# A change to a kernel

A Trainium2 kernel in Tile for eight cores. Each change is traced through the code before it is run; then its result is given, and at the end why.

## The inputs

From the reference program:

~~~python
D_MODEL = 1024
BATCH = 1
SEQ = 512
DEPTH = 1
CHUNK = 64
HEAD_DIM = 64
A_HEADS = 4
IDX_HEADS = 4
IDX_DIM = 64
TOPK_MAX = 256
A_QBLOCK = 64
B_HEADS = 4
B_PREV_CHUNKS = 8
B_REL_PAST = 256
B_REL_FUTURE = CHUNK - 1
B_REL_SIZE = B_REL_PAST + B_REL_FUTURE + 1
C_HEADS = 4
C_KV_HEADS = 2
WINDOW = 128
C_PREV_CHUNKS = WINDOW // CHUNK - 1
D_HEADS = 4
SB_QBLOCK = 128
T5_BUCKETS = 32
T5_MAX_DIST = 128
T5_HEADS = A_HEADS + C_HEADS
N_BRANCH = 4
BRANCH_WIDTH = 4 * HEAD_DIM
D_FF = -(-(8 * D_MODEL) // (3 * 256)) * 256
ALPHA = (2 * DEPTH) ** 0.25
BETA = (8 * DEPTH) ** -0.25
LN_EPS = 1e-5
NEG_INF = -1e30
IN_WIDTH = sum(IN_SIZES)
kernel_name = 'hybrid_chunk_streaming_block'
_drawn_inputs = setup_float32
def setup_float32(seed: int = 0) -> dict:
    key = jax.random.key(0)
    ks = jax.random.split(key, 14)
    def nrm(k, shape, scale):
        return jax.random.normal(k, shape, jnp.float32) * scale
    return {
        'x': nrm(ks[0], (BATCH, SEQ, D_MODEL), 1.0),
        'w_in': nrm(ks[1], (DEPTH, D_MODEL, IN_WIDTH), D_MODEL ** -0.5),
        'rel_bias_b': nrm(ks[2], (DEPTH, B_REL_SIZE, B_HEADS), 0.5),
        'sinks_c': nrm(ks[3], (DEPTH, C_HEADS), 1.0),
        'w_branch': nrm(ks[4], (DEPTH, N_BRANCH, BRANCH_WIDTH, D_MODEL), BETA * BRANCH_WIDTH ** -0.5),
        'w_out': nrm(ks[5], (DEPTH, D_MODEL, D_MODEL), BETA * D_MODEL ** -0.5),
        'ln_mix_g': 1.0 + nrm(ks[6], (DEPTH, D_MODEL), 0.02),
        'ln_mix_b': nrm(ks[7], (DEPTH, D_MODEL), 0.02),
        'w_ffn_in': nrm(ks[8], (DEPTH, D_MODEL, 2 * D_FF), D_MODEL ** -0.5),
        'w_ffn_out': nrm(ks[9], (DEPTH, D_FF, D_MODEL), BETA * D_FF ** -0.5),
        'ln_ffn_g': 1.0 + nrm(ks[10], (DEPTH, D_MODEL), 0.02),
        'ln_ffn_b': nrm(ks[11], (DEPTH, D_MODEL), 0.02),
        't5_table': nrm(ks[12], (T5_BUCKETS, T5_HEADS), 0.5),
    }
def setup_float32(seed=0):
    import zlib
    import numpy as np
    out = dict(_drawn_inputs(seed))
    spreads = {}
    factors = {'rel_bias_b': 5.977,
     'sinks_c': 22.656,
     'ln_mix_b': 2.751,
     'ln_ffn_g': 8.556,
     'ln_ffn_b': 8.278,
     't5_table': 3.354}
    for name, (base, spread) in spreads.items():
        noise = np.random.default_rng([zlib.crc32(name.encode()), seed]).standard_normal(out[name].shape)
        drawn = base * np.exp(spread * noise) if base else spread * noise
        out[name] = jnp.asarray(drawn.astype(out[name].dtype))
    for name, factor in factors.items():
        out[name] = (out[name] * factor).astype(out[name].dtype)
    return out
def setup_inputs():
    return {k: jnp.asarray(v).astype(jnp.bfloat16) for k, v in setup_float32(0).items()}
~~~

## The kernel

This version passes the check below.

~~~python
import math
import numpy as np
import ml_dtypes
from concourse.libnrt import PhysicalAddress, get_dma_mask_from_physical, logical_to_physical_core_id
from concourse import mybir
import concourse.bass as bass
from concourse.masks import make_identity
from concourse.kernels.custom_comms.mesh import (
    tile_mesh_allgather_device,
    tile_mesh_alltoall_device,
)
BF = mybir.dt.bfloat16
F = mybir.dt.float32
AF = mybir.ActivationFunctionType
OP = mybir.AluOpType
AX = mybir.AxisListType
ET = mybir.EngineType
G = [list(range(8))]
ALPHA = 2 ** 0.25
EPS = 1e-5
NEG = -1e30
ALLC = ("core_a", "core_b", "hbm")
N_ARMS = 512
def input_shard_spec():
    return {
        "x": (None, ALLC, None),
        "w_ffn_out": (None, ALLC, None),
    }
def _bucket(rel):
    n = np.abs(rel)
    large = 8 + (np.log(np.maximum(n, 1).astype(np.float32) / np.float32(8))
                 / np.float32(math.log(16.0)) * np.float32(8)).astype(np.int32)
    large = np.minimum(large, 15)
    return np.where(rel > 0, 16, 0) + np.where(n < 8, n, large)
def _gather_route(arm):
    rank = arm.logical % 8
    phys = [logical_to_physical_core_id(arm.logical - rank + r, arm.node_id_4, trn_type="TRN2") for r in range(8)]
    assert phys[rank] == arm.pa.phys
    root = PhysicalAddress.from_phys(phys[0], node_id=arm.node_id_4)
    return rank, phys, root, [get_dma_mask_from_physical(p, phys[0]) for p in phys]
def _tables():
    u = np.arange(1024)
    sel5 = np.zeros((32, 1024), np.float32)
    sel5[_bucket(np.clip(u - 511, -511, 511)), u] = 1
    k = np.arange(512)
    adm = np.zeros((8, 512), np.float32)
    cm = np.zeros((8, 128), np.float32)
    md = np.zeros((8, 128, 4, 64), np.float32)
    p = np.arange(128)
    for c in range(8):
        adm[c] = np.where(k < 64 * (c + 1), 0.0, NEG)
        for kt in range(4):
            md[c, :, kt, :] = np.where((kt * 128 + p)[:, None] < 64 * c + np.arange(64)[None, :], 0.0, NEG)
    cm[0, :64] = NEG
    sq = np.zeros((8, 128, 4, 64), np.float32)
    for c in range(8):
        for t in range(64):
            sq[c, 64 * (c % 2) + t, c // 2, t] = 0.125
    cst = np.zeros((5, 128, 128), np.float32)
    q = p % 64
    same = (q[:, None] == q[None, :])
    lo, hi = p < 64, p >= 64
    cst[0] = -1.0 * (p[:, None] >= p[None, :])
    cst[1] = same * lo[:, None] * NEG
    cst[2] = same * hi[:, None] * NEG
    cst[3] = same
    cst[4] = same & ~(lo[:, None] & hi[None, :])
    b = lambda a: np.ascontiguousarray(a.astype(ml_dtypes.bfloat16))
    return dict(sel5=b(sel5), adm=b(adm), cm=b(cm), md=b(md.reshape(8, 128, 256)), sq=b(sq.reshape(8, 128, 256)), cst=b(cst.transpose(1, 0, 2)))
def kernel(tc, ins, outs):
    nc = tc.nc
    x, w_in, wbr, wout = ins["x"], ins["w_in"], ins["w_branch"], ins["w_out"]
    wfi, wfo = ins["w_ffn_in"], ins["w_ffn_out"]
    out = outs[0]
    T = {n: nc.inline_tensor(a, name="tb_" + n) for n, a in _tables().items()}
    spid = nc.sync.partition_id()
    gpid = nc.gpsimd.partition_id()
    dma = nc.sync.dma_start
    mm, act, V_, P_, S_ = nc.tensor.matmul, nc.scalar.activation, nc.vector, nc.gpsimd, nc.scalar
    with tc.sbuf_pool(name="sb", bufs=1) as sb, tc.psum_pool(name="ps", bufs=8) as pp, \
            tc.tile_pool(name="dr", bufs=1, space=bass.MemoryType.DRAM) as dr, \
            tc.manual_schedule(engines={ET.PE, ET.Activation, ET.DVE, ET.Pool, ET.SP}):
        share = dict(og0="al0", og1="al1", x1_0="xT0", x1_1="xT1", zp="wg", sg0="rel", t2="th0", t1="th1")
        def st(shape, dt, name):
            return sb.tile(shape, dt, name=name, tag=share.get(name, name))
        def pt(shape, name, dt=F):
            return pp.tile(shape, dt, name=name, tag="ps")
        def wcols(t, c0, n):
            return t[0, :, bass.ds(c0, n)].rearrange("(k p) c -> p k c", p=128)
        def dep(a, b):
            tc.add_manual_dep(a.ins if hasattr(a, "ins") else a, (b.ins if hasattr(b, "ins") else b).name,
                              mybir.DependencyInfo(mybir.DependencyClass.Sync, mybir.DependencyReason.DATA), reason="dma order")
        class Exchange:
            def __init__(self, stream, shared):
                self.cm = tc.collective(replica_groups=G, shared_outs=shared, sems=len(shared), stream=stream)
                self.cc, self.i, self.n = self.cm.__enter__(), 0, len(shared)
            def send(self, o, i, rearrange=None):
                sem = self.cc.sems[self.i]
                pat = dict(rearrange=rearrange) if rearrange else dict(repeat="R p f -> S p R f")
                inc = self.cc.remote_dma_broadcast_einops(o, i, remote_sem=sem, **pat)
                self.cc.wait_inc(sem, inc, acquire=[o])
                self.i += 1
                if self.i == self.n:
                    self.cm.__exit__(None, None, None)
        wz = st([128, 512], BF, "wz")
        V_.memset(wz[:], 0.0)
        xc = st([128, 512], BF, "xc")
        for h in range(2):
            dma(out=xc[64 * h:64 * h + 64, :], in_=x[0, :, 512 * h:512 * h + 512])
        adma = nc.scalar.dma_start
        apid = nc.scalar.partition_id()
        wik = st([128, 8, 68], BF, "wik")
        dma(out=wik[:], in_=w_in[0, :, 1024:1092].rearrange("(k p) c -> p k c", p=128))
        wiq = st([128, 8, 256], BF, "wiq")
        dma(out=wiq[:], in_=w_in[0, :, 768:1024].rearrange("(k p) c -> p k c", p=128))
        adm2 = st([128, 256], BF, "adm2")
        for j in range(2):
            adma(out=adm2[64 * j:64 * j + 64, :],
                in_=T["adm"][bass.ds(apid, 1), 256 * j:256 * j + 256].broadcast_to([64, 256]))
        nc.scalar.preload_act_table_set("exp_and_others")
        sel5 = st([32, 1024], BF, "sel5")
        adma(out=sel5[:], in_=T["sel5"][:, :])
        t5 = st([32, 8], BF, "t5")
        adma(out=t5[:], in_=ins["t5_table"][:, :])
        rb = st([64, 5, 4], BF, "rb")
        adma(out=rb[:], in_=ins["rel_bias_b"][0, :, :].rearrange("(k p) c -> p k c", p=64))
        off4 = spid * 128 + 256 + 836 * ((spid + 6) // 8) + 512 * (spid // 4) + 256 * ((spid + 2) // 8)
        w4 = st([128, 8, 256], BF, "w4")
        def load_w4(hf):
            for g in range(2):
                i_ = dma(out=w4[:, 4 * hf:4 * hf + 4, 128 * g:128 * g + 128],
                         in_=w_in[0, 512 * hf:512 * hf + 512, bass.ds(off4 + 256 * g, 128)].rearrange("(k p) c -> p k c", p=128))
                if hf == 0 and g == 0:
                    dep(i_, i_ikc)
        xT = [st([128, 8, 4, 64], BF, f"xT{h}") for h in range(2)]
        xTf = [t[:].rearrange("p r k t -> p r (k t)") for t in xT]
        ikT = st([128, 8, 64], BF, "ikT")
        ident = st([128, 128], BF, "ident")
        make_identity(nc, ident[:])
        ex1 = Exchange("e1", [xTf[0], ikT[:], xTf[1]])
        iqz = st([128, 4, 64], BF, "iqz")
        P_.memset(iqz[:], 0.0)
        flip = st([128, 128], BF, "flip")
        P_.memset(flip[:], 0.0)
        P_.affine_select(out=flip[0:64, 0:64], in_=flip[0:64, 0:64], compare_op=OP.not_equal, fill=1.0, base=-63,
                         pattern=[[1, 64]], channel_multiplier=1)
        def warm(n, nm):
            p = pt([128, 512], "pwarm" + nm)
            for i in range(n):
                mm(p[:], lhsT=wz[:, 0:128], rhs=wz[:], start=True, stop=True)
        warm(4, "0")
        xcT = st([128, 8, 64], BF, "xcT")
        p = pt([128, 4, 2, 64], "pxT", BF)
        for k in range(4):
            nc.tensor.transpose(p[:, k, :, :].rearrange("p h t -> p (h t)"), xc[:, 128 * k:128 * k + 128], ident[:])
        V_.tensor_copy(xcT[:].rearrange("p (h k) t -> p k h t", h=2), p[:])
        V_.tensor_copy(flip[64:128, 64:128], flip[0:64, 0:64])
        ex1.send(xTf[0], xcT[:, 0:4, :].rearrange("p k t -> p (k t)"))
        pik = pt([128, 64], "pik")
        for k in range(8):
            for j in range(2):
                mm(pik[64 * j:64 * j + 64, :], lhsT=wik[:, k, 0:64], rhs=xcT[:, k, :], start=(k == 0), stop=(k == 7))
        ikc = st([128, 64], BF, "ikc")
        i_ikc = V_.tensor_copy(ikc[:], pik[:])
        ex1.send(ikT[:], ikc[:])
        ex1.send(xTf[1], xcT[:, 4:8, :].rearrange("p k t -> p (k t)"))
        al = [st([128, 8, 512], BF, f"al{m}") for m in range(2)]
        qr = st([96, 8, 64], BF, "qr")
        gT = st([128, 4, 8, 64], BF, "gT")
        gTx = gT[:].rearrange("p i (h m) t -> p (i h) m t", h=2)
        ex2 = Exchange("e2", [al[0][:], qr[:], al[1][:], gTx])
        admz = st([128, 512], BF, "admz")
        cmz = st([128, 128], BF, "cmz")
        ones = st([128, 128], BF, "ones")
        nones = st([128, 128], BF, "nones")
        ones1k = st([128, 128], BF, "ones1k")
        epst = st([128, 3], F, "epst")
        qz = {b: st([128, 2, 128], BF, "qz" + b) for b in "ABCD"}
        P_.memset(admz[:], 0.0)
        P_.memset(cmz[:], 0.0)
        P_.memset(nones[:], -1.0)
        P_.memset(ones[:], 1.0)
        P_.memset(ones1k[:], 1.0 / 1024)
        P_.memset(epst[:], 0.0)
        P_.memset(epst[:, 1:2], EPS)
        for b in "DBCA":
            P_.memset(qz[b][:], 0.0)
        d1 = st([128, 128], BF, "d1")
        d2 = st([128, 128], BF, "d2")
        a_hi = float(np.float32(ml_dtypes.bfloat16(ALPHA)))
        a_lo = float(np.float32(ml_dtypes.bfloat16(ALPHA - a_hi)))
        P_.tensor_scalar(out=d1[:], in0=ident[:], scalar1=a_hi, scalar2=None, op0=OP.mult)
        P_.tensor_scalar(out=d2[:], in0=ident[:], scalar1=a_lo, scalar2=None, op0=OP.mult)
        warm(3, "00")
        piq = pt([128, 2, 64], "piq")
        for m in range(2):
            for k in range(8):
                mm(piq[:, m, :], lhsT=wiq[:, k, 128 * m:128 * m + 128], rhs=xcT[:, k, :], start=(k == 0), stop=(k == 7))
        for h2 in range(2):
            V_.tensor_copy(iqz[64 * h2:64 * h2 + 64, h2::2, :], piq[64 * h2:64 * h2 + 64, :, :])
        piw = pt([128, 4], "piw")
        for j in range(2):
            for k in range(8):
                mm(piw[64 * j:64 * j + 64, :], lhsT=xcT[:, k, :], rhs=wik[:, k, 64:68], start=(k == 0), stop=(k == 7))
        iw = st([128, 4], F, "iw")
        V_.tensor_copy(iw[:], piw[:])
        rel = st([128, 4, 256], F, "rel")
        S = st([128, 256], F, "S")
        for h in range(4):
            ps = pt([128, 256], f"psc{h}")
            for j in range(2):
                mm(ps[64 * j:64 * j + 64, :], lhsT=iqz[:, h, :], rhs=ikT[:, 4 * j:4 * j + 4, :], start=True, stop=True)
            act(out=rel[:, h, :], in_=ps[:], func=AF.Relu)
        for h in range(4):
            V_.scalar_tensor_tensor(out=S[:], in0=rel[:, h, :], scalar=iw[:, h:h + 1],
                                    in1=(adm2[:] if h == 0 else S[:]), op0=OP.mult, op1=OP.add)
        L = st([128, 128], F, "L")
        W = st([128, 256], F, "W")
        def topk(lo, hi):
            for it in range(lo, hi):
                V_.max(out=L[:, 8 * it:8 * it + 8], in_=(S if it == 0 else W)[:])
                if it < 15:
                    V_.match_replace(out=W[:], in_to_replace=L[:, 8 * it:8 * it + 8],
                                     in_values=(S if it == 0 else W)[:], imm_value=-3e38)
        ext5 = st([8, 1024], BF, "ext5")
        extb = st([4, 1024], BF, "extb")
        pe5 = [pt([8, 512], f"pe5{h}") for h in range(2)]
        for h in range(2):
            mm(pe5[h][:], lhsT=t5[:], rhs=sel5[:, 512 * h:512 * h + 512], start=True, stop=True)
        peb = pt([4, 320], "peb")
        for k in range(5):
            mm(peb[:, 256 - 64 * k:320 - 64 * k], lhsT=rb[:, k, :], rhs=flip[0:64, 0:64], start=True, stop=True)
        S_.copy(extb[:, 255:575], peb[:])
        S_.copy(ext5[:, 0:512], pe5[0][:])
        S_.copy(ext5[:, 512:1024], pe5[1][:])
        P_.tensor_copy(extb[:, 0:255], extb[:, 255:256].broadcast_to([4, 255]))
        P_.tensor_copy(extb[:, 575:1024], extb[:, 574:575].broadcast_to([4, 449]))
        wq = st([128, 8, 96], BF, "wq")
        load_w4(0)
        load_w4(1)
        for i, c0 in enumerate((0, 1092, 1860)):
            dma(out=wq[:, :, 32 * i:32 * i + 32], in_=wcols(w_in, spid * 32 + c0, 32))
        mneg = st([128, 4, 64], BF, "mneg")
        selq = st([128, 4, 64], BF, "selq")
        dma(out=selq[:], in_=T["sq"][bass.ds(spid, 1), :, :].rearrange("o p (k q) -> p (o k) q", k=4))
        dma(out=mneg[:], in_=T["md"][bass.ds(spid, 1), :, :].rearrange("o p (k q) -> p (o k) q", k=4))
        wg = st([128, 8, 512], BF, "wg")
        def load_wg(hf):
            return dma(out=wg[:, :, 256 * hf:256 * hf + 256], in_=wcols(w_in, spid * 512 + (3140 + 256 * hf), 256))
        load_wg(0)
        wb = st([128, 4, 2, 1024], BF, "wb")
        def load_wb(i):
            return dma(out=wb[:, i, :, :], in_=wbr[0, i, :, :].rearrange("(k p) c -> p k c", p=128))
        d5 = dr.tile([8, 1024], BF, name="d5")
        db = dr.tile([4, 1024], BF, name="db")
        dma(out=d5[:], in_=ext5[:])
        dma(out=db[:], in_=extb[:])
        dma(out=admz[0:1, :], in_=T["adm"][bass.ds(spid, 1), :])
        biA = st([128, 2, 512], BF, "biA")
        biB = st([128, 2, 512], BF, "biB")
        biC = st([128, 2, 128], BF, "biC")
        def load_bias(t, d, r0, u0, n):
            for h2 in range(2):
                a = d[r0 + h2:r0 + h2 + 1, u0:u0 + 8] if u0 is not None else d[r0 + h2:r0 + h2 + 1, bass.ds(448 - spid * 64, 8)]
                dma(out=t[64 * h2:64 * h2 + 64, :, :], in_=bass.AP(a.tensor, a.offset, [[1, 64], [2048, 2], [1, n]]))
        load_bias(biB, db, 0, None, 512)
        load_bias(biC, d5, 4, 384, 128)
        load_bias(biA, d5, 0, None, 512)
        dma(out=cmz[0:1, :], in_=T["cm"][bass.ds(spid, 1), :])
        load_wg(1)
        snk = st([128, 2], BF, "snk")
        for h2 in range(2):
            dma(out=snk[64 * h2:64 * h2 + 64, :], in_=ins["sinks_c"][0:1, h2::2].broadcast_to([64, 2]))
        cst = st([128, 5, 128], BF, "cst")
        dma(out=cst[:], in_=T["cst"][:, :, :])
        ntri, ndup, m1, m2 = cst[:, 0, :], [cst[:, 1, :], cst[:, 2, :]], cst[:, 3, :], cst[:, 4, :]
        topk(0, 15)
        lnb = st([128, 4, 512], BF, "lnb")
        def load_ln(i):
            n = ("ln_mix_g", "ln_mix_b", "ln_ffn_g", "ln_ffn_b")[i]
            for h in range(2):
                dma(out=lnb[64 * h:64 * h + 64, i, :], in_=ins[n][0:1, 512 * h:512 * h + 512].broadcast_to([64, 512]))
        warm(2, "1")
        blk = [st([128, 512], BF, f"blk{m}") for m in range(2)]
        pb = [pt([128, 512], f"p4_{m}") for m in range(2)]
        for h in range(2):
            for k4 in range(4):
                k = 4 * h + k4
                mm(pb[0][:], lhsT=w4[:, k, 0:128], rhs=xT[h][:, :, k4, :], start=(k == 0), stop=(k == 7))
            for kt in range(4):
                for k4 in range(4):
                    k = 4 * h + k4
                    for j in range(2):
                        mm(pb[1][64 * j:64 * j + 64, 128 * kt:128 * kt + 128], lhsT=xT[h][:, 2 * kt + j, k4, :],
                           rhs=w4[:, k, 128:256], start=(k == 0 and kt == 0), stop=(k == 7 and kt == 3))
        S_.copy(blk[0][:], pb[0][:])
        ex2.send(al[0][:], blk[0][:])
        i_b1 = S_.copy(blk[1][:], pb[1][:])
        pq = pt([96, 512], "pqq")
        for k in range(8):
            mm(pq[:], lhsT=wq[:, k, :], rhs=xT[k // 4][:, :, k % 4, :], start=(k == 0), stop=(k == 7))
        qs = st([96, 512], BF, "qs")
        S_.mul(qs[:], pq[:], 0.125)
        ex2.send(qr[:], qs[:].rearrange("p (s t) -> p s t", s=8), "R p S t -> S p R t")
        ex2.send(al[1][:], blk[1][:])
        i_ = load_wb(3)
        dep(i_, i_b1)
        for i in (1, 2, 0):
            load_wb(i)
        alf = [t[:].rearrange("p r t -> p (r t)") for t in al]
        def qz_D():
            p = pt([128, 2, 64], "pqD")
            for pr in range(2):
                for kt in range(4):
                    mm(p[:, pr, :], lhsT=al[1][:, 4 + pr, 128 * kt:128 * kt + 128], rhs=selq[:, kt, :],
                       start=(pr == 0 and kt == 0), stop=(pr == 1 and kt == 3))
            for h2 in range(2):
                S_.copy(qz["D"][64 * h2:64 * h2 + 64, :, 64 * h2:64 * h2 + 64], p[64 * h2:64 * h2 + 64, :, :])
        def qz_(b):
            bi = "ABC".index(b)
            for h2 in range(2):
                for hf in range(2):
                    r0 = 64 * h2 + 32 * hf
                    P_.tensor_copy(qz[b][r0:r0 + 32, :, 64 * h2:64 * h2 + 64], qr[32 * bi:32 * bi + 32, 2 * h2 + hf::4, :])
        kC = st([128, 2, 128], BF, "kC")
        vCT = st([128, 128], BF, "vCT")
        for kv in range(2):
            for h2 in range(2):
                P_.tensor_copy(kC[64 * h2:64 * h2 + 64, kv, :], alf[0][64 * kv:64 * kv + 64, bass.ds(gpid * 64 + (4 * 512 - 64), 128)])
        P_.tensor_copy(vCT[:], alf[0][:, bass.ds(gpid * 64 + (5 * 512 - 64), 128)])
        qz_("B")
        qz_("C")
        qz_("A")
        half = st([128, 128], F, "half")
        P_.tensor_scalar(out=half[:], in0=m1, scalar1=0.5, scalar2=None, op0=OP.mult)
        sgn = st([128, 1], F, "sgn")
        P_.memset(sgn[0:64, :], 1.0)
        P_.memset(sgn[64:128, :], -1.0)
        gt4 = st([128, 4, 512], BF, "gt4")
        th = [st([128, 512], F, f"th{i}") for i in range(2)]
        pg = {}
        def gate_mm(m, k0=0, k1=8):
            if k0 == 0:
                pg[m] = pt([128, 512], f"pg{m}")
            for k in range(k0, k1):
                mm(pg[m][:], lhsT=wg[:, k, 128 * m:128 * m + 128], rhs=xT[k // 4][:, :, k % 4, :], start=(k == 0), stop=(k == 7))
        def gate_act(m):
            act(out=th[m % 2][:], in_=pg[m][:], func=AF.Tanh, scale=0.5)
            if m < 2:
                return act(out=gt4[:, m, :], in_=th[m % 2][:], func=AF.Copy, scale=0.5, bias=0.5)
        def gate_fin(m, eng):
            return eng.tensor_scalar(out=gt4[:, m, :], in0=th[m % 2][:], scalar1=0.5, scalar2=0.5, op0=OP.mult, op1=OP.add)
        oT = st([128, 4, 2, 64], BF, "oT")
        sp = [st([128, 4, 128], BF, f"sp{pr}") for pr in range(2)]
        aT = [st([128, 4, 128], BF, f"aT{pr}") for pr in range(2)]
        pD, plB, plA, pZ = {}, {}, {}, {}
        def d_z0(pr, nm, stop):
            p = pt([128, 4, 128], f"{nm}{pr}")
            mm(p[:].rearrange("p k (h q) -> p k h q", h=2), lhsT=ident[:],
               rhs=mneg[:].unsqueeze(2).broadcast_to([128, 4, 2, 64]), start=True, stop=False)
            for kt in range(4):
                mm(p[:, kt, :], lhsT=al[0][:, 6 + pr, 128 * kt:128 * kt + 128], rhs=qz["D"][:, pr, :], start=False,
                   stop=(stop and kt == 3))
            return p
        def b_logits(pr):
            plB[pr] = p = pt([128, 512], f"plB{pr}")
            mm(p[:], lhsT=flip[:], rhs=biB[:, pr, :], start=True, stop=False)
            mm(p[:], lhsT=ones[:], rhs=admz[:], start=False, stop=False)
            mm(p[:], lhsT=qz["B"][:, pr, :], rhs=al[0][:, 2 + pr, :], start=False, stop=True)
        def d_suf(pr):
            pD[pr] = p = d_z0(pr, "pD", False)
            for kt in range(4):
                for k3 in range(kt, 4):
                    mm(p[:, kt, :], lhsT=(ntri if k3 == kt else nones[:]), rhs=sp[pr][:, k3, :], start=False, stop=(kt == 3))
        for m in range(2):
            gate_mm(m)
            gate_act(m)
        for pr in range(2):
            b_logits(pr)
        qz_D()
        def d_first(pr):
            pZ[pr] = d_z0(pr, "pZ", True)
            act(out=sp[pr][:], in_=pZ[pr][:], func=AF.Softplus)
        d_first(0)
        topk(15, 16)
        L2 = st([64, 128], F, "L2")
        V_.tensor_scalar(out=L2[:], in0=L[64:128, :], scalar1=-1e29, scalar2=None, op0=OP.max)
        mx = st([64, 128], F, "mx")
        V_.tensor_tensor(out=mx[:], in0=L[0:64, :], in1=L2[:, ::-1], op=OP.max)
        thr = st([128, 1], F, "thr")
        V_.tensor_reduce(out=thr[0:64, :], in_=mx[:], axis=AX.X, op=OP.min)
        V_.tensor_copy(thr[64:128, :], thr[0:64, :])
        lt = st([128, 256], BF, "lt")
        eq = st([128, 256], BF, "eq")
        cnt = st([128, 2], F, "cnt")
        cntb = st([128, 2], BF, "cntb")
        V_.tensor_scalar(out=lt[:], in0=S[:], scalar1=thr[:], scalar2=0.0, op0=OP.is_lt, op1=OP.add, accum_out=cnt[:, 0:1])
        V_.tensor_scalar(out=eq[:], in0=S[:], scalar1=thr[:], scalar2=0.0, op0=OP.is_equal, op1=OP.add, accum_out=cnt[:, 1:2])
        V_.tensor_copy(cntb[:], cnt[:])
        d_first(1)
        nc.scalar.preload_act_table_set("exp_and_others")
        mxn, e = {}, {}
        rsm = {b: st([128, 2], F, "rsm" + b) for b in "ABC"}
        es = st([128, 2], F, "es")
        def rmax(p, nm, sink=None):
            m = st([128, 1], F, "mx" + nm)
            mxn[nm] = m[:]
            V_.tensor_reduce(out=m[:], in_=p, axis=AX.X, op=OP.max, negate=True)
            if sink is not None:
                V_.tensor_tensor(out=m[:], in0=m[:], in1=sink, op=OP.min)
        def expo(p, n, nm):
            e[nm] = st([128, n], BF, "e" + nm)
            act(out=e[nm][:], in_=p, func=AF.Exp, bias=mxn[nm], accum_out=rsm[nm[0]][:, int(nm[1]):int(nm[1]) + 1])
        def norm(b):
            if b == "C":
                V_.tensor_add(rsm[b][:], rsm[b][:], es[:])
            V_.reciprocal(rsm[b][:], rsm[b][:])
            for pr in range(2):
                V_.tensor_scalar(out=e[f"{b}{pr}"][:], in0=e[f"{b}{pr}"][:], scalar1=rsm[b][:, pr:pr + 1], scalar2=None, op0=OP.mult)
        nsnk = st([128, 2], F, "nsnk")
        P_.tensor_scalar(out=nsnk[:], in0=snk[:], scalar1=-1.0, scalar2=None, op0=OP.mult)
        sc = st([128, 256], F, "sc")
        V_.tensor_tensor_scan(out=sc[:], data0=eq[:], data1=eq[:], initial=0.0, op0=OP.add, op1=OP.bypass)
        P_.tensor_tensor(out=sc[:], in0=sc[:], in1=eq[:], op=OP.mult)
        pCl = pt([128, 2, 128], "plC")
        for pr in range(2):
            mm(pCl[:, pr, :], lhsT=flip[:], rhs=biC[:, pr, :], start=(pr == 0), stop=False)
            mm(pCl[:, pr, :], lhsT=ones[:], rhs=cmz[:], start=False, stop=False)
            mm(pCl[:, pr, :], lhsT=qz["C"][:, pr, :], rhs=kC[:, pr, :], start=False, stop=(pr == 1))
        for pr in range(2):
            plA[pr] = p = pt([128, 512], f"plA{pr}")
            mm(p[:], lhsT=flip[:], rhs=biA[:, pr, :], start=True, stop=False)
            mm(p[:], lhsT=qz["A"][:, pr, :], rhs=al[0][:, pr, :], start=False, stop=False)
        gate_mm(2)
        pc = pt([128, 1], "pcnt")
        mm(pc[:], lhsT=m1, rhs=cntb[:, 0:1], start=True, stop=False)
        mm(pc[:], lhsT=m2, rhs=cntb[:, 1:2], start=False, stop=True)
        rmax(plB[0][:], "B0")
        lim = st([128, 1], F, "lim")
        V_.tensor_scalar(out=lim[:], in0=pc[:], scalar1=-384.0, scalar2=0.0, op0=OP.add, op1=OP.max)
        drop = st([128, 256], BF, "drop")
        V_.scalar_tensor_tensor(out=drop[:], in0=sc[:], scalar=lim[:], in1=lt[:], op0=OP.is_gt, op1=OP.add)
        gate_act(2)
        gate_fin(2, P_)
        expo(plB[0][:], 512, "B0")
        rmax(plB[1][:], "B1")
        expo(plB[1][:], 512, "B1")
        mxC = st([128, 2], F, "mxC")
        V_.tensor_reduce(out=mxC[:], in_=pCl[:], axis=AX.X, op=OP.max, negate=True)
        V_.tensor_tensor(out=mxC[:], in0=mxC[:], in1=nsnk[:], op=OP.min)
        V_.tensor_tensor(out=es[:], in0=mxC[:], in1=nsnk[:], op=OP.subtract)
        for pr in range(2):
            mxn[f"C{pr}"] = mxC[:, pr:pr + 1]
        gate_mm(3, 0, 4)
        for pr in range(2):
            for j in range(2):
                mm(plA[pr][:, 256 * j:256 * j + 256], lhsT=ndup[j], rhs=drop[:], start=False, stop=(j == 1))
            rmax(plA[pr][:], f"A{pr}")
        gate_mm(3, 4, 8)
        for pr in range(2):
            expo(pCl[:, pr, :], 128, f"C{pr}")
        act(out=es[:], in_=es[:], func=AF.Exp)
        gate_act(3)
        i_g3 = gate_fin(3, P_)
        ex2.send(gTx, gt4[:].rearrange("p m (s t) -> p m s t", s=8), "R p m S t -> S p R m t")
        for pr in range(2):
            expo(plA[pr][:], 512, f"A{pr}")
        norm("B")
        norm("C")
        d_suf(0)
        d_suf(1)
        eT = {}
        pB = pt([128, 8, 128], "ptB", BF)
        pC = pt([128, 3, 128], "ptC", BF)
        def tr_e(p, nm, n, o):
            for kt in range(n // 128):
                nc.tensor.transpose(p[:, o + kt, :], e[nm][:, 128 * kt:128 * kt + 128], ident[:])
        eTB = st([128, 8, 128], BF, "eTB")
        eTC = st([128, 3, 128], BF, "eTC")
        for pr in range(2):
            eT[f"A{pr}"] = st([128, 4, 128], BF, f"eTA{pr}")
            eT[f"B{pr}"] = eTB[:, 4 * pr:4 * pr + 4, :]
            eT[f"C{pr}"] = eTC[:, pr:pr + 1, :]
        act(out=aT[0][:], in_=pD[0][:], func=AF.Exp)
        for pr in range(2):
            tr_e(pB, f"B{pr}", 512, 4 * pr)
        for pr in range(2):
            tr_e(pC, f"C{pr}", 128, pr)
        nc.tensor.transpose(pC[:, 2, :], vCT[:], ident[:])
        act(out=aT[1][:], in_=pD[1][:], func=AF.Exp)
        S_.copy(eTC[:], pC[:])
        norm("A")
        V_.tensor_copy(eTB[:], pB[:])
        wo = st([128, 8, 1024], BF, "wo")
        for hf in range(4):
            i_ = dma(out=wo[:, 2 * hf:2 * hf + 2, :],
                     in_=wout[0, 256 * hf:256 * hf + 256, :].rearrange("(k p) c -> p k c", p=128))
            if hf == 1:
                dep(i_, i_g3)
        load_ln(0)
        load_ln(1)
        wf1 = st([128, 2, 4, 736], BF, "wf1")
        wf2 = st([128, 3, 1024], BF, "wf2")
        def load_wf1(hf):
            for g in range(2):
                for h in range(2):
                    dma(out=wf1[:, hf, 2 * h:2 * h + 2, 384 * g:384 * g + 352],
                        in_=wfi[0, 512 * h + 256 * hf:512 * h + 256 * hf + 256, bass.ds(spid * 352 + 2816 * g, 352)]
                        .rearrange("(b p) c -> p b c", p=128))
        def dup_wf1(hf):
            P_.tensor_copy(wf1[:, hf, :, 352:384], wf1[:, hf, :, 704:736])
        load_wf1(0)
        load_wf1(1)
        x1 = [st([128, 8, 2, 64], BF, f"x1_{h}") for h in range(4)]
        x1f = [t[:].rearrange("p r h t -> p r (h t)") for t in x1]
        ex3 = Exchange("e3", x1f)
        def branch_mm(i, hf):
            p = pt([128, 4, 64], f"py{i}{hf}")
            for mt in range(4):
                for pr in range(2):
                    c0 = 512 * hf + 128 * mt
                    mm(p[:, mt, :], lhsT=wb[:, i, pr, c0:c0 + 128], rhs=oT[:, i, pr, :], start=(pr == 0), stop=(pr == 1))
            return p
        yf = {i: st([128, 8, 64], BF, f"yf{i}") for i in (1, 2, 3)}
        ys = st([128, 8, 64], BF, "ys")
        def pv(po, b, pr, src=None):
            for h2 in range(2):
                for kt in range(4):
                    mm(po[64 * h2:64 * h2 + 64, pr, :], lhsT=al[1][:, "AB?D".index(b) * 2 + pr, 128 * kt + 64 * h2:128 * kt + 64 * h2 + 64],
                       rhs=(eT[f"{b}{pr}"] if src is None else src)[:, kt, 64 * h2:64 * h2 + 64], start=(kt == 0), stop=(kt == 3))
        pA_ = [pt([128, 4, 128], f"ptA{pr}", BF) for pr in range(2)]
        for pr in range(2):
            tr_e(pA_[pr], f"A{pr}", 512, 0)
        V_.tensor_copy(eT["A0"][:], pA_[0][:])
        S_.copy(eT["A1"][:], pA_[1][:])
        poB = pt([128, 2, 64], "poB")
        for pr in range(2):
            pv(poB, "B", pr)
        V_.tensor_copy(oT[:, 1, :, :], poB[:])
        poD = pt([128, 2, 64], "poD")
        for pr in range(2):
            pv(poD, "D", pr, aT[pr])
        V_.tensor_copy(oT[:, 3, :, :], poD[:])
        poC = pt([128, 2, 64], "poC")
        for pr in range(2):
            for h2 in range(2):
                mm(poC[64 * h2:64 * h2 + 64, pr, :], lhsT=eTC[:, 2, 64 * pr:64 * pr + 64],
                   rhs=eT[f"C{pr}"][:, 0, 64 * h2:64 * h2 + 64], start=True, stop=True)
        S_.copy(oT[:, 2, :, :], poC[:])
        yf0 = st([128, 8, 64], BF, "yf0")
        yT = st([128, 8, 64], BF, "yT")
        py = {}
        def gated(i, hf, via, eng=V_, add=True):
            k = slice(4 * hf, 4 * hf + 4)
            o, src = (yf0 if i == 0 else yf[i])[:, k, :], py[i, hf][:]
            if via:
                S_.copy(o, src)
                src = o
            eng.tensor_tensor(out=o, in0=src, in1=gT[:, i, k, :], op=OP.mult)
            if add:
                total(i, hf, eng)
        def total(i, hf, eng=V_):
            k = slice(4 * hf, 4 * hf + 4)
            if i == 1:
                eng.tensor_tensor(out=ys[:, k, :], in0=yf[3][:, k, :], in1=yf[1][:, k, :], op=OP.add)
            elif i == 2:
                eng.tensor_tensor(out=ys[:, k, :], in0=ys[:, k, :], in1=yf[2][:, k, :], op=OP.add)
            elif i == 0:
                eng.tensor_tensor(out=yT[:, k, :], in0=ys[:, k, :], in1=yf0[:, k, :], op=OP.add)
        py[1, 0] = branch_mm(1, 0)
        gated(1, 0, False, V_, False)
        py[3, 0] = branch_mm(3, 0)
        gated(3, 0, False)
        total(1, 0)
        poA = pt([128, 2, 64], "poA")
        for pr in range(2):
            pv(poA, "A", pr)
        S_.copy(oT[:, 0, :, :], poA[:])
        py[2, 0] = branch_mm(2, 0)
        gated(2, 0, False)
        py[3, 1] = branch_mm(3, 1)
        gated(3, 1, True, P_, False)
        py[0, 0] = branch_mm(0, 0)
        gated(0, 0, False)
        py[1, 1] = branch_mm(1, 1)
        gated(1, 1, True, V_, False)
        py[2, 1] = branch_mm(2, 1)
        gated(2, 1, True, V_, False)
        nc.scalar.preload_act_table_set("sqrt_and_others")
        py[0, 1] = branch_mm(0, 1)
        total(1, 1)
        gated(0, 1, False, V_, False)
        total(2, 1)
        total(0, 1)
        dup_wf1(0)
        pz = [pt([128, 256], f"pzo{a}") for a in range(2)]
        for a in range(2):
            mm(pz[a][:], lhsT=d1[:], rhs=xc[:, 256 * a:256 * a + 256], start=True, stop=False)
            mm(pz[a][:], lhsT=d2[:], rhs=xc[:, 256 * a:256 * a + 256], start=False, stop=False)
        for k, a in [(k, a) for k in range(4) for a in range(2)] + [(k, a) for a in range(2) for k in range(4, 8)]:
            for h in range(2):
                mm(pz[a][64 * h:64 * h + 64, :], lhsT=yT[:, k, :], rhs=wo[:, k, 512 * h + 256 * a:512 * h + 256 * a + 256],
                   start=False, stop=(k == 7))
        def ln_stats(stats, n, nm):
            mv = st([128, 3], F, "mv" + nm)
            V_.bn_aggr(out=mv[:, 0:2], in_=stats)
            pm = pt([128, 3], "pm" + nm)
            V_.tensor_tensor(out=mv[:, 2:3], in0=mv[:, 0:1], in1=sgn[:], op=OP.mult)
            mm(pm[:], lhsT=half[:], rhs=mv[:], start=True, stop=True)
            if nm == "1":
                warm(5, "w3")
            av = st([128, 3], F, "av" + nm)
            V_.tensor_tensor(out=av[:], in0=pm[:], in1=epst[:], op=OP.add)
            std = st([128, 1], F, "std" + nm)
            act(out=std[:], in_=av[:, 2:3], func=AF.Sqrt, scale=av[:, 2:3], bias=av[:, 1:2])
            return av[:, 0:1], std
        bs1 = st([128, 2, 6], F, "bs1")
        for a in range(2):
            V_.bn_stats(out=bs1[:, a, :], in_=pz[a][:])
        mean, std = ln_stats(bs1[:], 1, "1")
        t1 = st([128, 512], F, "t1")
        rs1 = st([128, 1], F, "rs1")
        x1b = st([128, 512], BF, "x1b")
        for b, (u, w) in enumerate(((0, 128), (128, 256), (256, 512))):
            c = slice(u, w)
            V_.scalar_tensor_tensor(out=t1[:, c], in0=pz[u // 256][:, u % 256:u % 256 + w - u], scalar=mean, in1=lnb[:, 0, c], op0=OP.subtract, op1=OP.mult)
            if u == 0:
                V_.reciprocal(rs1[:], std[:])
            V_.scalar_tensor_tensor(out=x1b[:, c], in0=t1[:, c], scalar=rs1[:], in1=lnb[:, 1, c], op0=OP.mult, op1=OP.add)
            for c0 in range(u, w, 128):
                p = pt([128, 128], f"px1{c0}", BF)
                nc.tensor.transpose(p[:], x1b[:, c0:c0 + 128], ident[:])
                x1c = st([128, 128], BF, f"x1c{c0}")
                i_x1 = S_.copy(x1c[:], p[:])
                ex3.send(x1f[c0 // 128], x1c[:])
            if u < 256:
                warm(2 + u // 128, f"w{u}")
        dup_wf1(1)
        nc.scalar.preload_act_table_set("silu_and_others")
        i_ = dma(out=wf2[:, 0:2, :], in_=wfo[0, 0:256, :].rearrange("(k p) c -> p k c", p=128))
        dma(out=wf2[0:96, 2, :], in_=wfo[0, 256:352, :])
        dep(i_, i_x1)
        load_ln(2)
        load_ln(3)
        zrt = st([128, 4, 8, 2, 64], BF, "zr")
        zr = [zrt[:, q, :, :, :] for q in range(4)]
        ex4 = Exchange("e4", zr[:3] + [zr[3][:, :, h, :] for h in range(2)])
        rhi = st([128, 256], BF, "rhi")
        rlo = st([128, 256], BF, "rlo")
        P_.tensor_scalar(out=t1[:], in0=t1[:], scalar1=rs1[:], scalar2=None, op0=OP.mult)
        P_.tensor_tensor(out=t1[:], in0=t1[:], in1=lnb[:, 1, :], op=OP.add)
        P_.tensor_scalar(out=t1[:], in0=t1[:], scalar1=ALPHA, scalar2=None, op0=OP.mult)
        P_.tensor_copy(rhi[:], t1[:, 256:512])
        P_.tensor_tensor(out=rlo[:], in0=t1[:, 256:512], in1=rhi[:], op=OP.subtract)
        hT = st([128, 3, 512], BF, "hT")
        MM = (128, 128, 96)
        c0 = {"x": 256, "y": 640, "g0": 0, "u0": 384, "g1": 128, "u1": 512}
        pf = {}
        for a in range(2):
            for n in ("x", "y", "g0", "u0", "g1", "u1"):
                if a == 0:
                    pf[n] = pt([128, 512], "pf" + n)
                for b in range(2):
                    for h in range(2):
                        first, last, rhs = a == 0 and b == 0, a == 1 and b == 1, x1[2 * a + b][:, :, h, :]
                        if n == "y":
                            mm(pf[n][64 * h:64 * h + 64, :], lhsT=wf1[:, a, 2 * h + b, 640:704], rhs=rhs, start=first, stop=last)
                        else:
                            mm(pf[n][:], lhsT=wf1[:, a, 2 * h + b, c0[n]:c0[n] + 128], rhs=rhs,
                               start=(first and h == 0), stop=(last and h == 1))
        ut = st([96, 512], F, "ut")
        sg = {m: st([128, 512], F, f"sg{m}") for m in (2, 0, 1)}
        act(out=sg[2][0:96, :], in_=pf["x"][0:96, :], func=AF.Silu)
        V_.tensor_copy(ut[64:96, :], pf["x"][96:128, :])
        V_.tensor_copy(ut[0:64, :], pf["y"][64:128, :])
        V_.tensor_tensor(out=ut[0:64, :], in0=pf["y"][0:64, :], in1=ut[0:64, :], op=OP.add)
        V_.tensor_tensor(out=hT[0:96, 2, :], in0=ut[:], in1=sg[2][0:96, :], op=OP.mult)
        for m in range(2):
            act(out=sg[m][:], in_=pf[f"g{m}"][:], func=AF.Silu)
            V_.tensor_tensor(out=hT[:, m, :], in0=pf[f"u{m}"][:], in1=sg[m][:], op=OP.mult)
        nc.scalar.preload_act_table_set("sqrt_and_others")
        po2 = {}
        def out_mm(mt, ms):
            if mt not in po2:
                po2[mt] = pt([128, 512], f"po2_{mt}")
            for m in ms:
                mm(po2[mt][:], lhsT=wf2[0:MM[m], m, 128 * mt:128 * mt + 128], rhs=hT[0:MM[m], m, :],
                   start=(m == 2), stop=(m == 1))
        out_mm(0, (2, 0))
        out_mm(4, (2, 0))
        out_mm(1, (2, 0))
        zpt = st([128, 4, 2, 512], BF, "zp")
        zp = [zpt[:, q, :, :] for q in range(4)]
        pz2 = {}
        for q in range(4):
            for h in range(2):
                mt = q + 4 * h
                if mt == 7:
                    for c, ev in ((0, V_.tensor_copy), (256, S_.copy)):
                        p = pt([128, 256], f"po2_7{c}")
                        for m in (2, 0, 1):
                            mm(p[:], lhsT=wf2[0:MM[m], m, 896:1024], rhs=hT[0:MM[m], m, c:c + 256], start=(m == 2), stop=(m == 1))
                        ev(zp[q][:, h, c:c + 256], p[:])
                else:
                    out_mm(mt, (1,) if mt in (0, 4, 1) else (2, 0, 1))
                if h == 0:
                    S_.copy(zp[q][:, h, :], po2[mt][:])
                elif q < 3:
                    V_.tensor_copy(zp[q][:, h, :], po2[mt][:])
                if q == 3:
                    ex4.send(zr[q][:, :, h, :], zp[q][:, h, :].rearrange("p (s t) -> p s t", s=8), "R p S t -> S p R t")
            if q < 3:
                ex4.send(zr[q], zp[q].rearrange("p m (s t) -> p m s t", s=8), "R p m S t -> S p R m t")
        og = [st([128, 8, 256], BF, f"og{h}") for h in range(2)]
        cm5 = tc.collective(replica_groups=G, shared_outs=[og[0][:], og[1][:]], sems=2, stream="e5")
        cc5 = cm5.__enter__()
        ob = [st([128, 256], BF, f"ob{a}") for a in range(2)]
        bs2 = st([128, 4, 6], F, "bs2")
        t2 = st([128, 512], F, "t2")
        for q in range(4):
            a = q // 2
            if q == 0:
                pz2[0] = pt([128, 256], "pz20")
            if q == 2:
                for b in (2, 3):
                    pz2[b] = pt([128, 128], f"pz2{b}")
                    mm(pz2[b][:], lhsT=ident[:], rhs=rhi[:, 128 * b - 256:128 * b - 128], start=True, stop=False)
                    mm(pz2[b][:], lhsT=ident[:], rhs=rlo[:, 128 * b - 256:128 * b - 128], start=False, stop=False)
            o_ = pz2[0][:, 128 * q:128 * q + 128] if q < 2 else pz2[q][:]
            if q < 3:
                for r in range(8):
                    mm(o_, lhsT=zr[q][:, r, :, :], rhs=ident[:], start=(q == 0 and r == 0), stop=(q >= 1 and r == 7))
            else:
                for h in range(2):
                    for r in range(8):
                        mm(o_[64 * h:64 * h + 64, :], lhsT=zr[q][:, r, h, :], rhs=ident[:], start=False, stop=(r == 7))
            if q == 1:
                V_.tensor_tensor(out=t2[:, 0:256], in0=pz2[0][:], in1=t1[:, 0:256], op=OP.add)
                for b in range(2):
                    V_.bn_stats(out=bs2[:, b, :], in_=t2[:, 128 * b:128 * b + 128])
            if q >= 2:
                V_.bn_stats(out=bs2[:, q, :], in_=pz2[q][:])
        mean, std = ln_stats(bs2[:], 2, "2")
        rs2 = st([128, 1], F, "rs2")
        for a in range(2):
            for u, w, z in (((256, 384, pz2[2][:]), (384, 512, pz2[3][:])) if a else ((0, 256, t2[:, 0:256]),)):
                V_.scalar_tensor_tensor(out=t2[:, u:w], in0=z, scalar=mean, in1=lnb[:, 2, u:w], op0=OP.subtract, op1=OP.mult)
            if a == 0:
                V_.reciprocal(rs2[:], std[:])
            V_.scalar_tensor_tensor(out=ob[a][:], in0=t2[:, 256 * a:256 * a + 256], scalar=rs2[:], in1=lnb[:, 3, 256 * a:256 * a + 256],
                                    op0=OP.mult, op1=OP.add)
        for arm in tc.SwitchCoreId([ET.Pool], n=N_ARMS):
            rank, phys, root, masks = _gather_route(arm)
            for a in range(2):
                cc5.remote_dma(og[a][:, rank, :], ob[a][:], remote_sem=cc5.sems[a], pid=root.pnc, routing_id=root.rid,
                               dma_engine_mask=masks[rank])
            if rank == 0:
                for a in range(2):
                    cc5.wait_inc(cc5.sems[a], sum(bin(m).count("1") for m in masks), acquire=[og[a][:]])
        cm5.__exit__(None, None, None)
        with tc.If(spid == 0):
            for a in range(2):
                for h in range(2):
                    c0 = 512 * h + 256 * a
                    dma(out=out[0, :, c0:c0 + 256].rearrange("(r p) d -> p r d", p=64), in_=og[a][64 * h:64 * h + 64, :, :])
~~~

## The check

Each version is built for the chip and then run in the instruction-level simulator with its race detector on. The run must end, and the outputs must be finite and agree with the reference within bounds. A version can fail by a data race, a semaphore race, a deadlock, NaN or inf, wrong values, a read of memory that it has not written, or a refusal by the build. The simulator fills memory that was never written with NaN and refuses most reads of bytes that still belong to an earlier tile. Tile gives a tile its slot at its first write; tiles of one tag take their slots in the order in which the code first writes them, while other ready work may be reordered; a deadlock over slots is found when the kernel is built. The race detector takes semaphore waits and drains, with what follows from them, as order. Queue order serves between TensorE's matmuls and transposes, except in the row-tile case below; on another engine it does not order a compute instruction's write after an earlier compute instruction's read, whatever the distance. It also counts as data races, when nothing orders them, two engines on one PSUM bank and 32-partition quadrant, reads included; two matmuls from different row tiles of one tiling mode into one bank and quadrant; and two Pool instructions in which different Q7 cores both read or both write the same 16 partitions, the cores being counted from each operand's start partition. A wait on an engine's compute instruction covers its earlier compute instructions. Most reads of SBUF or PSUM bytes last written under another tensor's name are refused, padding included.

## Change 1, to the kernel above

~~~diff
--- before.py
+++ after.py
@@ -447,8 +447,8 @@
         expo(plB[1][:], 512, "B1")
         mxC = st([128, 2], F, "mxC")
         V_.tensor_reduce(out=mxC[:], in_=pCl[:], axis=AX.X, op=OP.max, negate=True)
-        V_.tensor_tensor(out=mxC[:], in0=mxC[:], in1=nsnk[:], op=OP.min)
-        V_.tensor_tensor(out=es[:], in0=mxC[:], in1=nsnk[:], op=OP.subtract)
+        P_.tensor_tensor(out=mxC[:], in0=mxC[:], in1=nsnk[:], op=OP.min)
+        P_.tensor_tensor(out=es[:], in0=mxC[:], in1=nsnk[:], op=OP.subtract)
         for pr in range(2):
             mxn[f"C{pr}"] = mxC[:, pr:pr + 1]
         gate_mm(3, 0, 4)
~~~

### Trace

1. The diff has one hunk with two lines. `V_.tensor_tensor(out=mxC[:], in0=mxC[:], in1=nsnk[:], op=OP.min)` moves to `P_`, and so does the following subtract into `es`. Buffers: `mxC`, `nsnk` and `es`, each `st([128, 2], F, ...)`, each under its own tag in the SBUF pool. No PSUM bank, semaphore number, shape or index changes. The first line of the group, the `V_.tensor_reduce` from `pCl`, stays on Vector.

2. Are the operands legal on Pool? The Trainium skill's PSUM page bars GpSimd from PSUM. The PSUM read is `in_=pCl[:]`, and it stays on `V_`. The two moved lines touch only `mxC`, `nsnk` and `es`, which all come from `st`, hence SBUF. All are fp32, start partition 0, 128 partitions, 2 elements. Subtract on Pool already occurs in `P_.tensor_tensor(out=rlo[:], ... op=OP.subtract)`. Min on Pool occurs nowhere else in the kernel. The GPSIMD page lists elementwise add, mul and max as work that is slower on Pool, not as refused, but does not name min. No printed line refuses min; a small doubt about the build stays.

3. Who writes the bytes before the first read? `nsnk` is written by `P_.tensor_scalar(out=nsnk[:], in0=snk[:], scalar1=-1.0, ...)`, a full [128, 2] write, and `snk` is filled in both halves by the two DMAs over `h2`. `mxC` is fully written by the reduce, one value per `pr`. `es` gets its first write from the subtract, [128, 2], before `act(out=es[:], in_=es[:], func=AF.Exp)`. No byte is read unwritten.

4. Is Pool to Pool safe? The min writes `mxC` and the subtract reads it. The skill says that consecutive Pool instructions are not a barrier between Q7 cores. Every operand starts at partition 0, so core k handles 16k to 16k+15 in both lines: core 0 reads 0–15 that core 0 wrote, core 3 reads 48–63, core 7 reads 112–127. No two cores meet on a 16-partition group, and Tile tracks the RAW on `mxC` as a dependency. The earlier `nsnk` write has the same mapping. The neighbours are `gate_fin(2, P_)` and `gate_fin(3, P_)`, on `gt4` and `th`, which are other buffers.

5. Is the new crossing Vector to Pool to Activation ordered? The min reads and overwrites `mxC` after the Vector reduce: RAW and WAW, so Tile emits a wait. `expo(pCl[:, pr, :], 128, f"C{pr}")` takes `bias=mxn["C0"]`, which is `mxC[:, 0:1]`, then `mxC[:, 1:2]`. The dictionary holds access patterns of the same tile, so the dependency is now on the Pool writer. Could the subtract read `mxC` while Activation reads it? Those are two reads of SBUF, which is harmless. The `es` exponential follows the subtract by RAW and WAW. `norm("C")` on Vector reads `es` after that exponential by RAW.

6. Did the removed Vector work guard the bank of `pCl`? Vector reduces the bank, then Activation reads it in `expo`. Previously Activation waited for the Vector min. Now it waits for the Pool min, which waited for the Vector reduce, so the reduce is complete by what follows from the waits. Tile's same-bank tracking between two engines also covers this pair. No collision opens.

7. Can the Pool queue deadlock? Its program order is the `sc` product, `gate_fin(2)`, min, subtract, `gate_fin(3)`, the `gTx` send. The min needs the Vector reduce, behind `rmax(plB[1])` and `drop`. `drop` needs `sc` (earlier on Pool) and `lim` from `pc`. `gate_fin(2)` needs `gate_act(2)`, ahead of every Activation instruction that waits for the min. On Activation: B0, B1, C0, C1, `es`, `gate_act(3)`. C0 waits for the min; `gate_fin(3)` waits for `gate_act(3)` and comes after the min on Pool. The graph runs one way.

8. PSUM slots: written from `plB0` on are `plB0`, `plB1`, `plC`, `plA0`, `plA1`, `pg2`, `pcnt`, `pg3`, eight for eight. `pD0` next needs a release, first `plB0` after `expo` B0, which does not depend on the moved lines. `plC` is released after C1, which waits only for the min. No cycle over slots.

9. Cross-core: the `gTx` send already stood behind C0 and C1 through `gate_act(3)`, so every core already needed the local min first. Values: min and subtract of fp32, same operands, same order; `es` still holds min minus `nsnk`, the sink exponent.

10. Nothing found fails. The riskiest new access is the Activation read of `mxC` as bias after the Pool min; it closes through `mxn[f"C{pr}"] = mxC[:, pr:pr + 1]`, the same tile, so Tile places the wait. The remaining doubt is whether the build takes min on Pool. The forecast is a pass.

Verdict before the run: it passes the check (chance of passing: 84 in 100).

### Result

The version was refused by the build.

~~~text
AssertionError: tensor_tensor on nc.gpsimd: min with in0 dt.float32, in1 dt.float32 and out dt.float32 has no Pool-engine datapath: with a floating-point out the Pool engine runs only pow, or add, subtract and mult on floating-point inputs (neuron-cc: NCC_IBIR766 "the Pool engine only supports pow/add/subtract/mult for float TensorTensor", or NCC_IXCG966 / NCC_IXCG083 when in0 is a 32- or 64-bit integer); use nc.vector.tensor_tensor
~~~

## Trying a fix

The build stops at a `tensor_tensor` on `nc.gpsimd` with op min, whose in0, in1 and out are all float32. The only such line is the first moved one, `P_.tensor_tensor(out=mxC[:], in0=mxC[:], in1=nsnk[:], op=OP.min)`: `mxC` and `nsnk` are both `st([128, 2], F, ...)`. With a floating-point out, a Pool `tensor_tensor` runs only pow, or add, subtract and mult on floating-point inputs. Step 2 left this open as a small doubt. The second moved line is a float32 subtract, which the message allows, and the other Pool `tensor_tensor` calls use mult, add or subtract. A repair can put this `tensor_tensor` min on an engine that has it. The message names `nc.vector.tensor_tensor`, and the reduce that writes `mxC` already runs there. Only the min line goes back; the subtract into `es` stays on Pool.

~~~diff
--- before.py
+++ after.py
@@ -448,5 +448,5 @@
         mxC = st([128, 2], F, "mxC")
         V_.tensor_reduce(out=mxC[:], in_=pCl[:], axis=AX.X, op=OP.max, negate=True)
-        P_.tensor_tensor(out=mxC[:], in0=mxC[:], in1=nsnk[:], op=OP.min)
+        V_.tensor_tensor(out=mxC[:], in0=mxC[:], in1=nsnk[:], op=OP.min)
         P_.tensor_tensor(out=es[:], in0=mxC[:], in1=nsnk[:], op=OP.subtract)
         for pr in range(2):
~~~

With the min on Vector, no Pool `tensor_tensor` is left with an op outside the allowed list. The Pool subtract now waits for the Vector min through `mxC`, and the Activation exponential of `es` waits for the subtract. Pool and Activation both only read `mxC` in SBUF. The subtract needs nothing that waits for a later Pool instruction, so no cycle arises. The remaining risk is a fault that the refusal hid. Chance of passing: 95 in 100.

The patched version passed the check.

The run confirms that the build takes the float32 subtract on Pool and that the Vector to Pool to Activation chain through `mxC` and `es` passes the check; the patched version was not run on a chip. The patch cures the fault and adds no order beyond what the subtract needs. It gives up half of the change, the move of the min. No other printed place needs mending.

## Why change 1 failed

The rule comes from the builder: with a floating-point output, the choice of engine for a `tensor_tensor` depends on its ALU operation as well as on memory and dtypes, and a float min lies outside Pool's set. The assertion ends the build, so scheduling, slots and semaphores never come into play. Before the change `V_` on the min line protected it, and the subtract needed no such protection.

The trace in hindsight. Step 2 went wrong. It noticed that "Min on Pool occurs nowhere else in the kernel" and then closed with "No printed line refuses min; a small doubt about the build stays". It took the table's max entry as a remark about speed only and went on as if an operation not refused on paper were available on Pool. The operand check covered memory, dtype and start partition but did not settle the ALU operation for float32.

The printed code gave a warning: the float min and max operations, `op=OP.max` into `mx` and `op=OP.min` in `rmax` among them, are on `V_`. That pattern suggests the limit without proving it.

Step 10 repeated the doubt about min and still forecast a pass. Steps 4 to 9 examine ordering, queues and slots, which the refusal makes moot for the failing version.

Step 8 is also inexact: its list of PSUM tiles written from `plB0` on leaves out `pqD`, `pZ0` and `pZ1`, and `plB0` is not the first of its eight to be released, because `gate_act(2)`, the only reader of `pg2`, stands before `expo` B0 on Activation. Neither slip bears on the refusal. Step 2 judged the other operation in the hunk, subtract, rightly, and the patched version passes with it on Pool.

To carry over. When a `tensor_tensor` moves from Vector to Pool, check its ALU operation together with the dtypes: with a floating-point output Pool takes only pow, or add, subtract and mult on floating-point inputs, so a float32 min is refused.
